# Earlier start of the first expert pair: selection built straight from the PSUM counts, the first token gather split into smaller pieces in other PSUM banks, and the routing scratch repacked

A Trainium2 kernel in raw Bass, reviewed for correctness before it was run.

## The reference

~~~python
import jax, jax.numpy as jnp
from jax import lax
import numpy as np
D_MODEL = 1024
BATCH = 1
SEQ = 256
DEPTH = 1
CHUNK = 64
N_MEM = 256
EPS = 1e-6
ROPE_THETA = 10000.0
RET_HEADS = 4
RET_DK = 64
RET_DV = 128
SWA_HEADS = 4
SWA_KV_HEADS = 2
SWA_DH = 64
SWA_WINDOW = 128
SWA_WIN_CHUNKS = SWA_WINDOW // CHUNK
MEM_HEADS = 4
MEM_DH = 64
N_EXPERTS = 32
TOP_K = 4
D_EXPERT = D_MODEL
SWIGLU_LIMIT = 7.0
SWIGLU_ALPHA = 1.702
MOE_BLOCK = 256
RET_QK_W = RET_HEADS * RET_DK
RET_V_W = RET_HEADS * RET_DV
SWA_Q_W = SWA_HEADS * SWA_DH
SWA_KV_W = SWA_KV_HEADS * SWA_DH
MEM_Q_W = MEM_HEADS * MEM_DH
MEM_KV_W = 2 * MEM_HEADS * MEM_DH
MIX_WIDTH = RET_V_W + SWA_Q_W + MEM_Q_W
IN_SPLITS = (RET_QK_W, RET_QK_W, RET_V_W, RET_V_W, SWA_Q_W, SWA_KV_W, SWA_KV_W, MEM_Q_W)
IN_WIDTH = RET_QK_W * 2 + RET_V_W * 2 + SWA_Q_W + SWA_KV_W * 2 + MEM_Q_W
kernel_name = "hybrid_retention_swa_memory_moe_block"
def rms_norm(x, g):
    xf = x.astype(jnp.float32)
    y = xf * lax.rsqrt(jnp.mean(xf * xf, axis=-1, keepdims=True) + EPS)
    return (y * g.astype(jnp.float32)).astype(x.dtype)
def rope_tables(positions, dim):
    inv = ROPE_THETA ** (-jnp.arange(0, dim, 2, dtype=jnp.float32) / dim)
    ang = positions.astype(jnp.float32)[..., None] * inv
    return jnp.cos(ang), jnp.sin(ang)
def apply_rope(x, cos, sin):
    x1, x2 = jnp.split(x.astype(jnp.float32), 2, axis=-1)
    c = cos[:, :, None, :]
    s = sin[:, :, None, :]
    return jnp.concatenate([x1 * c - x2 * s, x2 * c + x1 * s], axis=-1).astype(x.dtype)
def retention(q, k, v, g, positions):
    B, S = q.shape[0], q.shape[1]
    nc = S // CHUNK
    f32 = jnp.float32
    cos, sin = rope_tables(positions, RET_DK)
    q = apply_rope(q, cos, sin).astype(f32)
    k = apply_rope(k, cos, sin).astype(f32) * (RET_DK ** -0.5)
    log_gamma = jnp.log1p(-(2.0 ** (-5.0 - jnp.arange(RET_HEADS, dtype=f32))))
    idx = jnp.arange(CHUNK, dtype=f32)
    intra = jnp.exp(log_gamma[:, None, None] * jnp.abs(idx[:, None] - idx[None, :]))
    q_dec = jnp.exp(log_gamma[:, None] * (idx + 1.0)[None, :]).T
    k_dec = jnp.exp(log_gamma[:, None] * (CHUNK - 1.0 - idx)[None, :]).T
    chunk_dec = jnp.exp(log_gamma * CHUNK)
    qc = q.reshape(B, nc, CHUNK, RET_HEADS, RET_DK)
    kc = k.reshape(B, nc, CHUNK, RET_HEADS, RET_DK)
    vc = v.astype(f32).reshape(B, nc, CHUNK, RET_HEADS, RET_DV)
    scores = jnp.einsum('bnihd,bnjhd->bnhij', qc, kc) * intra
    o_intra = jnp.einsum('bnhij,bnjhe->bnihe', scores, vc)
    kv = jnp.einsum('bnjhd,bnjhe->bnhde', kc * k_dec[None, None, :, :, None], vc)
    def step(state, kv_n):
        return state * chunk_dec[None, :, None, None] + kv_n, state
    _, prev = lax.scan(step, jnp.zeros((B, RET_HEADS, RET_DK, RET_DV), f32), jnp.moveaxis(kv, 1, 0))
    prev = jnp.moveaxis(prev, 0, 1)
    o_inter = jnp.einsum('bnihd,bnhde->bnihe', qc * q_dec[None, None, :, :, None], prev)
    o = (o_intra + o_inter).reshape(B, S, RET_HEADS, RET_DV)
    o = o * lax.rsqrt(jnp.mean(o * o, axis=-1, keepdims=True) + EPS)
    o = jax.nn.silu(g.astype(f32)) * o
    return o.reshape(B, S, RET_V_W).astype(v.dtype)
def sliding_window_attention(q, k, v, q_gain, k_gain, sinks, positions):
    B, S = q.shape[0], q.shape[1]
    nc = S // CHUNK
    grp = SWA_HEADS // SWA_KV_HEADS
    f32 = jnp.float32
    cos, sin = rope_tables(positions, SWA_DH)
    q = apply_rope(rms_norm(q, q_gain), cos, sin)
    k = apply_rope(rms_norm(k, k_gain), cos, sin)
    qc = q.astype(f32).reshape(B, nc, CHUNK, SWA_KV_HEADS, grp, SWA_DH)
    kc = k.astype(f32).reshape(B, nc, CHUNK, SWA_KV_HEADS, SWA_DH)
    vc = v.astype(f32).reshape(B, nc, CHUNK, SWA_KV_HEADS, SWA_DH)
    pad = SWA_WIN_CHUNKS - 1
    pw = ((0, 0), (pad, 0), (0, 0), (0, 0), (0, 0))
    kp = jnp.pad(kc, pw)
    vp = jnp.pad(vc, pw)
    kb = jnp.concatenate([kp[:, w:w + nc] for w in range(SWA_WIN_CHUNKS)], axis=2)
    vb = jnp.concatenate([vp[:, w:w + nc] for w in range(SWA_WIN_CHUNKS)], axis=2)
    logits = jnp.einsum('bnihgd,bnjhd->bnhgij', qc, kb) * (SWA_DH ** -0.5)
    key_chunk = (jnp.arange(nc)[:, None] - pad
                 + (jnp.arange(SWA_WIN_CHUNKS * CHUNK) // CHUNK)[None, :])
    valid = key_chunk >= 0
    logits = jnp.where(valid[None, :, None, None, None, :], logits, -jnp.inf)
    sink = sinks.astype(f32).reshape(SWA_KV_HEADS, grp)[None, None, :, :, None, None]
    m = jnp.maximum(jnp.max(logits, axis=-1, keepdims=True), sink)
    p = jnp.exp(logits - m)
    attn = p / (jnp.sum(p, axis=-1, keepdims=True) + jnp.exp(sink - m))
    o = jnp.einsum('bnhgij,bnjhd->bnihgd', attn, vb)
    return o.reshape(B, S, SWA_Q_W).astype(v.dtype)
def memory_attention(q, mk, mv, q_gain, k_gain):
    B, S = q.shape[0], q.shape[1]
    f32 = jnp.float32
    qn = rms_norm(q, q_gain).astype(f32)
    kn = rms_norm(mk, k_gain).astype(f32)
    logits = jnp.einsum('bshd,bmhd->bhsm', qn, kn) * (MEM_DH ** -0.5)
    attn = jax.nn.softmax(logits, axis=-1)
    o = jnp.einsum('bhsm,bmhd->bshd', attn, mv.astype(f32))
    return o.reshape(B, S, MEM_Q_W).astype(mv.dtype)
def moe_ffn(h, w_router, b_router, w_up, b_up, w_down, b_down):
    B, S, D = h.shape
    T = B * S
    TK = T * TOP_K
    ht = h.reshape(T, D)
    logits = (ht @ w_router + b_router).astype(jnp.float32)
    top_val, top_idx = lax.top_k(logits, TOP_K)
    gates = jax.nn.softmax(top_val, axis=-1)
    flat_e = top_idx.reshape(TK).astype(jnp.int32)
    flat_t = jnp.arange(TK, dtype=jnp.int32) // TOP_K
    flat_g = gates.reshape(TK)
    order = jnp.argsort(flat_e)
    se = flat_e[order]
    counts = jnp.zeros((N_EXPERTS,), jnp.int32).at[flat_e].add(1)
    starts = jnp.cumsum(counts) - counts
    padded = ((counts + MOE_BLOCK - 1) // MOE_BLOCK) * MOE_BLOCK
    pad_ends = jnp.cumsum(padded)
    pad_starts = pad_ends - padded
    dest = pad_starts[se] + (jnp.arange(TK, dtype=jnp.int32) - starts[se])
    n_rows = ((TK + MOE_BLOCK - 1) // MOE_BLOCK) * MOE_BLOCK + N_EXPERTS * MOE_BLOCK
    n_blocks = n_rows // MOE_BLOCK
    row_tok = jnp.full((n_rows,), T, jnp.int32).at[dest].set(flat_t[order])
    row_gate = jnp.zeros((n_rows,), jnp.float32).at[dest].set(flat_g[order])
    block_e = jnp.minimum(
        jnp.searchsorted(pad_ends, jnp.arange(n_blocks, dtype=jnp.int32) * MOE_BLOCK, side='right'),
        N_EXPERTS - 1).astype(jnp.int32)
    h_pad = jnp.concatenate([ht, jnp.zeros((1, D), ht.dtype)], axis=0)
    def expert_block(args):
        e, tok, gate = args
        xb = h_pad[tok]
        hu = xb @ w_up[e] + b_up[e]
        x_glu, x_lin = jnp.split(hu, 2, axis=-1)
        x_glu = jnp.minimum(x_glu, SWIGLU_LIMIT)
        x_lin = jnp.clip(x_lin, -SWIGLU_LIMIT, SWIGLU_LIMIT)
        act = x_glu * jax.nn.sigmoid(SWIGLU_ALPHA * x_glu) * (x_lin + 1.0)
        y = act @ w_down[e] + b_down[e]
        return y * gate[:, None].astype(y.dtype)
    y = lax.map(expert_block, (block_e, row_tok.reshape(n_blocks, MOE_BLOCK),
                               row_gate.reshape(n_blocks, MOE_BLOCK)))
    out = jax.ops.segment_sum(y.reshape(n_rows, D), row_tok, num_segments=T + 1)[:T]
    return out.reshape(B, S, D).astype(h.dtype)
def setup_inputs(seed: int = 0) -> dict:
    key = jax.random.key(seed)
    ks = jax.random.split(key, 24)
    f32 = jnp.float32
    nrm = lambda k, shape, s: jax.random.normal(k, shape, f32) * s
    gain = lambda k, shape: 1.0 + 0.02 * jax.random.normal(k, shape, f32)
    x = jax.random.normal(ks[0], (BATCH, SEQ, D_MODEL), f32)
    mem = jax.random.normal(ks[1], (BATCH, N_MEM, D_MODEL), f32)
    offsets = jax.random.randint(ks[2], (BATCH, 1), 0, 64, dtype=jnp.int32) * CHUNK
    positions = (offsets + jnp.arange(SEQ, dtype=jnp.int32)[None, :]).astype(jnp.int32)
    return {
        "x": x,
        "mem": mem,
        "positions": positions,
        "g_mix": gain(ks[3], (DEPTH, D_MODEL)),
        "g_mem": gain(ks[4], (DEPTH, D_MODEL)),
        "w_in": nrm(ks[5], (DEPTH, D_MODEL, IN_WIDTH), D_MODEL ** -0.5),
        "w_mem_kv": nrm(ks[6], (DEPTH, D_MODEL, MEM_KV_W), D_MODEL ** -0.5),
        "swa_q_gain": gain(ks[7], (DEPTH, SWA_DH)),
        "swa_k_gain": gain(ks[8], (DEPTH, SWA_DH)),
        "swa_sinks": nrm(ks[9], (DEPTH, SWA_HEADS), 0.5),
        "mem_q_gain": gain(ks[10], (DEPTH, MEM_DH)),
        "mem_k_gain": gain(ks[11], (DEPTH, MEM_DH)),
        "w_out": nrm(ks[12], (DEPTH, MIX_WIDTH, D_MODEL), MIX_WIDTH ** -0.5),
        "g_ffn": gain(ks[13], (DEPTH, D_MODEL)),
        "w_router": nrm(ks[14], (DEPTH, D_MODEL, N_EXPERTS), D_MODEL ** -0.5),
        "b_router": nrm(ks[15], (DEPTH, N_EXPERTS), 0.01),
        "w_up": nrm(ks[16], (DEPTH, N_EXPERTS, D_MODEL, 2 * D_EXPERT), D_MODEL ** -0.5),
        "b_up": nrm(ks[17], (DEPTH, N_EXPERTS, 2 * D_EXPERT), 0.01),
        "w_down": nrm(ks[18], (DEPTH, N_EXPERTS, D_EXPERT, D_MODEL), D_EXPERT ** -0.5),
        "b_down": nrm(ks[19], (DEPTH, N_EXPERTS, D_MODEL), 0.01),
    }
def reference(x, mem, positions, g_mix, g_mem, w_in, w_mem_kv, swa_q_gain, swa_k_gain, swa_sinks,
              mem_q_gain, mem_k_gain, w_out, g_ffn, w_router, b_router, w_up, b_up, w_down, b_down):
    B, S = x.shape[0], x.shape[1]
    split_at = []
    acc = 0
    for w in IN_SPLITS[:-1]:
        acc += w
        split_at.append(acc)
    for l in range(DEPTH):
        h = rms_norm(x, g_mix[l])
        proj = h @ w_in[l]
        rq, rk, rv, rg, sq, sk, sv, mq = jnp.split(proj, split_at, axis=-1)
        mkv = rms_norm(mem, g_mem[l]) @ w_mem_kv[l]
        mk, mv = jnp.split(mkv, 2, axis=-1)
        n_mem = mem.shape[1]
        o_ret = retention(rq.reshape(B, S, RET_HEADS, RET_DK), rk.reshape(B, S, RET_HEADS, RET_DK),
                          rv.reshape(B, S, RET_HEADS, RET_DV), rg.reshape(B, S, RET_HEADS, RET_DV),
                          positions)
        o_swa = sliding_window_attention(sq.reshape(B, S, SWA_HEADS, SWA_DH),
                                         sk.reshape(B, S, SWA_KV_HEADS, SWA_DH),
                                         sv.reshape(B, S, SWA_KV_HEADS, SWA_DH),
                                         swa_q_gain[l], swa_k_gain[l], swa_sinks[l], positions)
        o_mem = memory_attention(mq.reshape(B, S, MEM_HEADS, MEM_DH),
                                 mk.reshape(B, n_mem, MEM_HEADS, MEM_DH),
                                 mv.reshape(B, n_mem, MEM_HEADS, MEM_DH),
                                 mem_q_gain[l], mem_k_gain[l])
        x = x + jnp.concatenate([o_ret, o_swa, o_mem], axis=-1) @ w_out[l]
        x = x + moe_ffn(rms_norm(x, g_ffn[l]), w_router[l], b_router[l], w_up[l], b_up[l],
                        w_down[l], b_down[l])
    return x
_drawn_inputs = setup_inputs
def setup_inputs(seed=0):
    import zlib
    import numpy as np
    out = dict(_drawn_inputs(seed))
    spreads = {}
    factors = {'g_mem': 7.977,
     'swa_q_gain': 19.191,
     'swa_k_gain': 27.685,
     'swa_sinks': 8.0,
     'mem_q_gain': 6.196,
     'mem_k_gain': 5.577,
     'b_up': 36.727,
     'b_down': 42.49,
     'g_ffn': 4.505,
     'b_router': 7.242}
    for name, (base, spread) in spreads.items():
        noise = np.random.default_rng([zlib.crc32(name.encode()), seed]).standard_normal(out[name].shape)
        drawn = base * np.exp(spread * noise) if base else spread * noise
        out[name] = __import__('jax').numpy.asarray(drawn.astype(out[name].dtype))
    for name, factor in factors.items():
        out[name] = (out[name] * factor).astype(out[name].dtype)
    return out
~~~

## The kernel before

This version passed the check below.

Parts that the change does not touch are left out, as marked.

~~~python
from contextlib import ExitStack
import numpy as np
import concourse.bass as bass
from concourse import mybir
P = 128
CHUNK = 64
EPS = 1e-6
ROPE_THETA = 10000.0
RET_HEADS, RET_DV = 4, 128
SWA_HEADS, SWA_KV_HEADS = 4, 2
MEM_HEADS = 4
DH = 64
TOP_K = 4
LIMIT = 7.0
ALPHA = 1.702
SCALE = DH ** -0.5
MASKED = -1e30
FAR = 1e9
GONE = 3.0e38
SLOTS = 64
RING = 12
SLOT_COLS = 4096
# ... lines 23 to 25 left out
ALU = mybir.AluOpType
ACT = mybir.ActivationFunctionType
AX_X = mybir.AxisListType.X
TWO_PI_HI = 6.28125
TWO_PI_MID = float(np.float32(np.round((2 * np.pi - TWO_PI_HI) * 2.0 ** 20) / 2.0 ** 20))
TWO_PI_LO = float(np.float32(2 * np.pi - TWO_PI_HI - TWO_PI_MID))
ROUND = 12582912.0
PI = float(np.float32(np.pi)) - 2.0 ** -22
CONST_WIDTHS = {"ident": P, "iota": SLOTS, "half": 2, "row": 18, "before": P, "inv": DH // 2, "band": 6, "dist": 3 * P}
CONST_AT = {}
CONST_COLS = 0
# ... lines 37 to 39 left out
KEPT_CONSTS, EARLY_CONSTS, NARROW_CONSTS = CONST_AT["row"][1], CONST_AT["before"][1], CONST_AT["band"][1]
ROW_WIDTHS = {"swa_q": DH, "swa_k": DH, "mem_q": DH, "mem_k": DH, "sinks": SWA_HEADS, "b_router": 32}
ROW_AT = {}
ROW_COLS = 0
# ... lines 44 to 46 left out
GAIN_ROWS = ROW_AT["sinks"][0]
def shape_constants(n_experts):
# ... lines 49 to 67 left out
    put("before", p[:, None] < p[None, :])
    put("half", np.broadcast_to(np.arange(2), (P, 2)))
    pair = np.arange(18) % (n_experts // 2)
    put("row", p[:, None] % n_experts - 2.0 * pair[None, :])
    return c
def layer_kernel(nc, x, mem, x_turned, mem_turned, positions, w_mq, w_in, w_mem_kv, small_params, w_out_rows, w_router, w_moe, b_up,
                 b_down, constants, out):
    _, S, D = x.shape
    E = w_router.shape[2]
    F = b_up.shape[2] // 2
    TILES = S // P
    KD = D // P
    KF = F // P
    PAIRS = E // 2
    BLOCKS = S // SLOTS
    N = 512
    MQ_BANKS = RV_BANKS = RET_O_BANKS = (2, 7)
    MIXED_BANKS = (0, 1, 3, 4)
    HEAD_BANKS = (5, 6, 0, 1)
    RET_BANKS = (2, 7, 3, 4)
    H2_BANKS, H2_LAST = (2, 7, 5, 6), 3
    ROUTE_BANKS, COUNT_BANKS = (2, 5), (2, 4)
    FIRST_GATHER_BANKS, GATHER_BANKS = (6, 3, 7, 7), (3, 1)
    DOWN_BANKS, TURN_BANKS, BACK_BANK = (0, 2), (0, 1), 2
    RESULT_BANKS = (4, 5, 6, 7)
    assert (S, D, F, E) == (256, 1024, 1024, P // 4) and mem.shape[1] == S
    MIX_CHUNKS = 8
    UP_CHUNKS = KD
    DOWN_CHUNKS = KF // 2
    PAIR_CHUNKS = UP_CHUNKS + DOWN_CHUNKS
    TWOS = PAIR_CHUNKS // 2
    assert RING == PAIR_CHUNKS
    FIRST_ORDER = (0, 1, 4, 5, 2, 3, 6, 7, 8, 9, 10, 11)
    SECOND_PIECES = {0: (0, 1, 2), **{j: (0, 2, 4) for j in range(1, 6)}}
    THIRD_PIECES = (0, 1, 2, 4)
    LATE_SLOT = 10
    LATE_PIECES = ((2048, 4096), (0, 1024), (1024, 2048))
    TWO_LOADS = [int(sum(1 + (len(LATE_PIECES) - 1 if j == LATE_SLOT else j == LATE_SLOT + 1) + (len(SECOND_PIECES[j]) - 1 if j in SECOND_PIECES else 1)
                         for j in (2 * d, 2 * d + 1))) for d in range(TWOS)]
    BDOWN_PAIR = 8
    WIDE = (4, 12)
    FIRST_PIECES = (0, 1, 2, 4, KD)
    GAIN_COLS = 3 * KD
    FILLING = 8
    with ExitStack() as ctx:
        def sb(name, shape, dt=F32):
            return ctx.enter_context(nc.sbuf_tensor(name, shape, dt))
        def sem(name):
            return ctx.enter_context(nc.semaphore(name))
        psum = ctx.enter_context(nc.psum_tensor("psum", [P, 8, N], F32))
# ... lines 118 to 120 left out
        at = [RING * SLOT_COLS]
        def carve(cols):
            at[0] += cols
            assert at[0] < everything.shape[1]
# ... lines 125 to 144 left out
        sel_and_gated = carve(2 * TILES * P)
        sel, gated = (tiles(a) for a in (sel_and_gated[:, 0:TILES * P], sel_and_gated[:, TILES * P:]))
        back_cols = carve(TILES * P)
        back = tiles(back_cols)
        expert_start = at[0]
        XT_cols, early_half, sig = carve(KD * P), carve(KF * P + D), carve(N)
        actT_cols, Y = early_half[:, 0:KF * P], early_half[:, KF * P:]
        XT, actT = (a.rearrange("p (k s) -> p k s", k=KD) for a in (XT_cols, actT_cols))
        glu, lin = Y[:, 0:N], Y[:, N:2 * N]
        def borrowed(buffer, *widths):
            at, parts = 0, []
            for n in widths:
                parts.append(buffer[:, at:at + n])
                at += n
            assert at <= buffer.shape[1]
            return parts
        angle, cos2, sin2, cosr, sinr, pos_f = borrowed(XT_cols, 4 * TILES * (DH // 2), *[TILES * DH] * 4, TILES)
        angle = angle.rearrange("p (a t n) -> p a t n", a=4, t=TILES)
        cos2, sin2, cosr, sinr = (tiles(a) for a in (cos2, sin2, cosr, sinr))
        pos_i = pos_f.bitcast(I32)
        wr, = borrowed(back_cols, KD * E)
        gain_rows, = borrowed(actT_cols, GAIN_ROWS)
        router, narrow_const, late_rows = borrowed(sig, TILES * E * 5 + SLOTS, NARROW_CONSTS - EARLY_CONSTS, ROW_COLS - GAIN_ROWS)
        wr = wr.rearrange("p (k e) -> p k e", k=KD)
        logits, chosen, spared, powers, spots = (tiles(router[:, i * TILES * E:(i + 1) * TILES * E]) for i in range(5))
        iota_one = router[:, TILES * E * 5:]
        ones, before = borrowed(sel_and_gated[:, TILES * P:], P, P)
        small, = borrowed(gatesT_cols, 256)
        dist, = borrowed(Y, CONST_COLS - NARROW_CONSTS)
        swa_gain, = borrowed(sig, 6 * DH)
        swa_gain = swa_gain.rearrange("p (h d) -> p h d", h=6)
        w_mq_sb, mem_sb = taken(0, KD * 256, TILES * D)
        w_mq_sb = w_mq_sb.rearrange("p (k n) -> p k n", k=KD)
        mem_sb = mem_sb.rearrange("p (t d) -> p t d", t=TILES)
        w_group = [everything[:, n * SLOT_COLS:(n + 1) * SLOT_COLS] for n in (1, 2, 3, 9)]
        w_mem = everything[:, 10 * SLOT_COLS:11 * SLOT_COLS]
        memT_cols, mv, decay = taken(5, KD * S, 512, RET_HEADS * 3 * P)
        rv, retP_cols, rqk, rkT = taken(6, 1024, RET_HEADS * 3 * P, 1024, 512)
# ... lines 183 to 207 left out
        used = [0]
        def cols(n):
            used[0] += n
            assert used[0] <= small.shape[1]
            return small[:, used[0] - n:used[0]]
        ss_mem, rs_mem = cols(TILES), cols(TILES)
        ss_x, rs_x = cols(TILES), cols(TILES)
        ss_mk, rs_mk = cols(8), cols(8)
        ss_mq, rs_mq = cols(8), cols(8)
        ss_s, rs_s = cols(12), cols(12)
        ss_ret, rs_ret = cols(8), cols(8)
        ss_half = cols(5)
        mem_max, mem_neg, mem_sum, mem_inv = cols(8), cols(8), cols(8), cols(8)
        swa_max, swa_neg, swa_sum, swa_sink, swa_inv = cols(8), cols(8), cols(8), cols(8), cols(8)
        minus_half = cols(16)
        posf = cols(TILES)
        top_v = cols(32).rearrange("p (t j) -> p t j", t=TILES)
        top_neg, top_sum, top_inv = cols(TILES), cols(TILES), cols(TILES)
        top_g = cols(8).rearrange("p (t j) -> p t j", t=TILES)
        count_f = cols(1)
        def constant(name):
            lo, hi = CONST_AT[name]
            return const[:, lo:hi] if hi <= KEPT_CONSTS else narrow_const[:, lo - EARLY_CONSTS:hi - EARLY_CONSTS]
        def parameter(name):
            lo, hi = ROW_AT[name]
            return gain_rows[:, lo:hi] if hi <= GAIN_ROWS else late_rows[:, lo - GAIN_ROWS:hi - GAIN_ROWS]
        ident = constant("ident")
        ones_ready = sem("ones_ready")
        const_in, x_in, mem_in = (
            sem("const_in"), [sem("x_in0"), sem("x_in1")], [sem("mem_in0"), sem("mem_in1")])
        params_in, router_in = sem("params_in"), sem("router_in")
        xT_in, memT_in = [sem(f"xT_in{i}") for i in range(len(FIRST_PIECES) - 1)], sem("memT_in")
        swa_w_in = [sem(f"swa_w_in{i}") for i in range(len(FIRST_PIECES) - 1)]
        expert_biases_in, out_written = sem("expert_biases_in"), sem("out_written")
        w_mq_in, w_mem_in = sem("w_mq_in"), sem("w_mem_in")
# ... lines 243 to 274 left out
        cat_mem, cat_swa, ret_gated, ret_turned, cat_ret = (
            sem("cat_mem"), sem("cat_swa"), sem("ret_gated"), sem("ret_turned"), sem("cat_ret"))
        x2_half, h2_half, h2T_half, xt_first = sem("x2_half"), sem("h2_half"), sem("h2T_half"), sem("xt_first")
        mixed, x2_ready = sem("mixed"), sem("x2_ready")
        h2_turned, h2T_ready, routed, top_ready, top_exp = (
            sem("h2_turned"), sem("h2T_ready"), sem("routed"), sem("top_ready"), sem("top_exp"))
        chosen_ready, gates_ready, placed, count_ready = (
            sem("chosen_ready"), sem("gates_ready"), sem("placed"), sem("count_ready"))
        gates_turned, counted = sem("gates_turned"), sem("counted")
        sel_first = sem("sel_first")
        sel_ready, gated_ready, whose_ready = sem("sel_ready"), sem("gated_ready"), sem("whose_ready")
        biased, gathered, xt_ready = sem("biased"), sem("gathered"), sem("xt_ready")
        gathered_two = sem("gathered_two")
        glu_ready, lin1_ready = sem("glu_ready"), sem("lin1_ready")
        sig_ready, act_ready = sem("sig_ready"), sem("act_ready")
        up_done = sem("up_done")
        up_read = sem("up_read")
        gatesT_ready, bdown_used = sem("gatesT_ready"), sem("bdown_used")
        gated_turned, back_ready = sem("gated_turned"), sem("back_ready")
        act_turned, actT_ready = sem("act_turned"), sem("actT_ready")
        y_half = sem("y_half")
        down_half, y_ready, combined, y_added = sem("down_half"), sem("y_ready"), sem("combined"), sem("y_added")
        def pair_used(q):
            return q * PAIR_CHUNKS + (MIX_CHUNKS + PAIR_CHUNKS)
        def last_half_in(n, i):
# ... lines 300 to 303 left out
        def overflowing(eng):
            eng.wait_ge(count_ready, 1)
            return eng.value_load(count_i[0:1, 0:1], min_val=0, max_val=S) > SLOTS
        def further_blocks(eng, pair):
            with eng.Fori(0, BLOCKS - 1) as b:
# ... lines 309 to 313 left out
        def _(sp):
# ... lines 315 to 319 left out
            for t in range(TILES):
                sp.dma_start(xy[:, t], x[0, t * P:(t + 1) * P, :]).then_inc(x_in[t], 16)
            sp.dma_start(pos_i, positions).then_inc(const_in, 16)
            sp.dma_start(gain_rows, small_params[:, 0:GAIN_ROWS]).then_inc(params_in, 16)
            sp.dma_start(late_rows, small_params[:, GAIN_ROWS:]).then_inc(params_in, 16)
            sp.dma_start(slots[0][:, 0:2048], w_mq).then_inc(w_mq_in, 16)
            sp.dma_start(memT_cols, mem_turned.rearrange("p k n -> p (k n)")).then_inc(memT_in, 16)
# ... lines 327 to 329 left out
            sp.dma_start(const, constants[:, 0:KEPT_CONSTS]).then_inc(const_in, 16)
            sp.dma_start(before, constants[:, KEPT_CONSTS:EARLY_CONSTS]).then_inc(const_in, 16)
            sp.dma_start(narrow_const, constants[:, EARLY_CONSTS:NARROW_CONSTS]).then_inc(const_in, 16)
            sp.dma_start(dist, constants[:, NARROW_CONSTS:]).then_inc(const_in, 16)
            for n in range(3):
                sp.dma_start(w_group[n], w_in[n]).then_inc(w_group_in[n], 16)
# ... lines 336 to 407 left out
            def pair(q, p, single=0, begun=(0, 0, 0)):
                for d in range(TWOS):
                    if d < single:
                        for i, done in enumerate((two_in[d], odd_in[d])):
                            if i >= begun[d]:
                                wait_used(q, 2 * d + i)
                                sp.dma_start(slots[2 * d + i], chunk(q * PAIR_CHUNKS + 2 * d + i)).then_inc(done, 16)
                    else:
                        wait_used(q, 2 * d + 1)
# ... lines 417 to 426 left out
            def pair_before_last():
                q = PAIRS - 2
                for i, done in enumerate((two_in[0], odd_in[0])):
                    wait_used(q, i)
                    sp.dma_start(slots[i], chunk(q * PAIR_CHUNKS + i)).then_inc(done, 16)
                for d in range(1, TWOS - 2):
                    wait_used(q, 2 * d + 1)
                    sp.dma_start(two_slots[d], two_of_pair(q, d)).then_inc(two_in[d], 16)
                    credit(d)
                for j, done in zip(range(UP_CHUNKS, PAIR_CHUNKS), (two_in[4], odd_in[4], two_in[5], quarters_in[0])):
                    wait_used(q, j)
                    sp.dma_start(slots[j], chunk(q * PAIR_CHUNKS + j)).then_inc(done, 16)
                for arrived in (tenth_half_in, *quarters_in[1:]):
                    sp.sem_inc(arrived, 16)
            def last_pair():
                q = PAIRS - 1
                for j in range(UP_CHUNKS):
                    wait_used(q, j)
                    done = (odd_in if j % 2 else two_in)[j // 2]
                    sp.dma_start(slots[j], chunk(q * PAIR_CHUNKS + j)).then_inc(done, 16)
                for n in range(2):
                    for i in range(DOWN_CHUNKS):
# ... lines 449 to 453 left out
                        for k, done in enumerate(arrived):
                            first = n * SLOT_COLS // 2 + k * size
                            part = slice(first, first + size)
                            sp.dma_start(slots[j][:, part], chunk(q * PAIR_CHUNKS + j)[:, part]).then_inc(done, 16)
            def store_result():
                for n in range(2):
# ... lines 460 to 478 left out
        def _(pool):
# ... lines 480 to 485 left out
            step(nc.gpsimd.memset(minus_half, -0.5))
            def root(name, summed, done, ss, rs, width):
                n = ss.shape[1]
                pool.wait_ge(summed, done)
                step(nc.gpsimd.tensor_scalar(ss, ss, 1.0 / width, EPS, ALU.mult, ALU.add))
                nc.gpsimd.tensor_tensor(rs, ss, minus_half[:, 0:n], ALU.pow).then_inc(rstd[name], 1)
# ... lines 492 to 501 left out
            for t in range(TILES):
                last = 2 + t
                if t == 1:
                    pool.wait_ge(squares["ffn"], 4)
                    step(nc.gpsimd.tensor_tensor(ss_half[:, 1:2], ss_half[:, 1:2], ss_half[:, 3:4], ALU.add))
                    last = 4
                pool.wait_ge(squares["ffn"], last + 1)
                step(nc.gpsimd.tensor_tensor(ss_half[:, t:t + 1], ss_half[:, t:t + 1], ss_half[:, last:last + 1], ALU.add))
                nc.gpsimd.tensor_tensor(rs_ffn[:, t:t + 1], ss_half[:, t:t + 1], minus_half[:, 0:1], ALU.pow
                                        ).then_inc(rstd["ffn"], 1)
        @block.scalar
        def _(act):
# ... lines 514 to 634 left out
            def pair(q, bdown=False):
                for i in range(2):
                    act.wait_ge(glu_ready, 2 * q + (i + 1))
                    nc.scalar.activation(sig, glu, ACT.Sigmoid, scale=ALPHA).then_inc(sig_ready, 1)
                    if i == 0:
                        act.wait_ge(gated_turned, q + 1)
# ... lines 641 to 669 left out
        def _(dve):
            V = nc.vector
            count = [0]
            def step(ins):
                count[0] += 1
                ins.then_inc(dve_step, 1)
                dve.wait_ge(dve_step, count[0])
            def turned_gain(dst, src, gain0, k0, kn, n):
                g = norm_gain[:, gain0 + k0:gain0 + k0 + kn].unsqueeze(2).to_broadcast([P, kn, n])
                return V.tensor_tensor(dst, src.rearrange("p (k n) -> p k n", k=kn), g, ALU.mult)
            for i, k in enumerate(reversed(range(KD))):
                if i in FIRST_PIECES:
                    dve.wait_ge(xT_in[FIRST_PIECES.index(i)], 16)
                V.tensor_scalar(hT[:, k], hT[:, k], norm_gain[:, k:k + 1], None, ALU.mult).then_inc(hT_ready, 1)
            dve.wait_ge(const_in, 16 * 5)
            step(V.tensor_copy(posf, pos_i))
# ... lines 686 to 706 left out
            for t in range(TILES):
                V.tensor_scalar(cosr[:, t], cos2[:, t], rs_x[:, t:t + 1], None, ALU.mult)
                last = V.tensor_scalar(sinr[:, t], sin2[:, t], rs_x[:, t:t + 1], None, ALU.mult)
            last.then_inc(rotation_ready, 1)
            def heads(a, n):
                return a.rearrange("p (h d) -> p h d", h=n)
            def per_head(a, n, width=DH):
                return a.unsqueeze(2).to_broadcast([P, n, width])
            def over_heads(a, n):
                return a.unsqueeze(1).to_broadcast([P, n, a.shape[1]])
            def head_sums(name, src, ss, done, n):
                dve.wait_ge(squares[name], done)
                V.tensor_reduce(ss, heads(src, n), AX_X, ALU.add).then_inc(sums[name], 1)
            def normed(dst, src, rs, row_rs, n):
                step(V.tensor_scalar(rs, rs, row_rs, None, ALU.mult))
# ... lines 722 to 812 left out
            def add_mixed(c):
# ... lines 814 to 816 left out
                for lo, hi, ready in parts:
                    part = xy[:, t, n * N + lo:n * N + hi]
                    V.tensor_tensor(part, psum[:, MIXED_BANKS[c], lo:hi], part, ALU.add).then_inc(ready, 1)
            def take_h2(c):
                i, t = c // 2, c % 2
                if c == 3:
                    dve.wait_ge(h2_half, 1)
                    turned_gain(hT[:, 4:6, t * P:(t + 1) * P], psum[:, H2_BANKS[c], 0:2 * P], 2 * KD, 4, 2, P
                                ).then_inc(h2T_half, 1)
                    dve.wait_ge(h2_turned, c + 1)
                    turned_gain(hT[:, 6:8, t * P:(t + 1) * P], psum[:, H2_LAST, 0:2 * P], 2 * KD, 6, 2, P
                                ).then_inc(h2T_ready, 1)
                    return
                dve.wait_ge(h2_turned, c + 1)
                turned_gain(hT[:, 4 * i:4 * i + 4, t * P:(t + 1) * P], psum[:, H2_BANKS[c]], 2 * KD, 4 * i, 4, P
                            ).then_inc(h2T_ready, 1)
            def choose(t):
                dve.wait_ge(routed, t + 1)
                dve.wait_ge(rstd["ffn"], t + 1)
                step(V.scalar_tensor_tensor(out=logits[:, t], in0=psum[:, ROUTE_BANKS[t], 0:E], scalar=rs_ffn[:, t:t + 1],
                                            in1=parameter("b_router"), op0=ALU.mult, op1=ALU.add))
                step(V.max(top_v[:, t, 0:8], logits[:, t]))
                step(V.match_replace(spared[:, t], top_v[:, t].rearrange("p (a b) -> p a b", b=8)[:, :, 0:TOP_K],
                                     logits[:, t], -GONE))
                V.tensor_scalar(chosen[:, t], spared[:, t], -GONE, None, ALU.is_equal).then_inc(chosen_ready, 1)
                V.tensor_scalar(top_neg[:, t:t + 1], top_v[:, t, 0:1], -1.0, None, ALU.mult).then_inc(top_ready, 1)
            def weigh(t):
                dve.wait_ge(top_exp, t + 1)
                step(V.reciprocal(top_inv[:, t:t + 1], top_sum[:, t:t + 1]))
                V.scalar_tensor_tensor(out=gates[:, t], in0=powers[:, t], scalar=top_inv[:, t:t + 1], in1=chosen[:, t],
                                       op0=ALU.mult, op1=ALU.mult).then_inc(gates_ready, 1)
            def build_whose(p):
                V.tensor_scalar(whose.rearrange("p (e s) -> p e s", e=2),
                                constant("half").unsqueeze(2).to_broadcast([P, 2, SLOTS]), constant("row")[:, bass.ds(p, 1)], None,
                                ALU.is_equal).then_inc(whose_ready, 1)
            def place_and_select(t):
                dve.wait_ge(placed, t + 1)
                step(V.scalar_tensor_tensor(out=spots[:, t], in0=psum[:, COUNT_BANKS[t], 64:64 + E], scalar=1.0,
                                            in1=chosen[:, t], op0=ALU.add, op1=ALU.mult))
                for e in range(2):
                    last = V.tensor_scalar(sel[:, t, e * SLOTS:(e + 1) * SLOTS], iota_one, spots[:, t, e:e + 1],
                                           rs_ffn[:, t:t + 1], ALU.is_equal, ALU.mult)
                last.then_inc((sel_first, sel_ready)[t], 1)
            V.memset(top_v[:, :, 8:8 + TOP_K], GONE)
            V.tensor_scalar(iota_one, constant("iota"), 1.0, None, ALU.add)
            build_whose(0)
            add_mixed(0)
            add_mixed(1)
            take_h2(0)
            take_h2(1)
            add_mixed(2)
            take_h2(2)
            choose(0)
            place_and_select(0)
            add_mixed(3)
            take_h2(3)
            weigh(0)
# ... lines 874 to 876 left out
            def build_sel(q):
                for t in range(TILES):
                    for e in range(2):
                        last = V.tensor_scalar(sel[:, t, e * SLOTS:(e + 1) * SLOTS], constant("iota"),
                                               place[:, t, bass.ds(2 * q + e, 1)], rs_ffn[:, t:t + 1],
                                               ALU.is_equal, ALU.mult)
                last.then_inc(sel_ready, 1)
            def build_gated(q, p):
                for t in range(TILES):
                    for e in range(2):
                        last = V.tensor_scalar(gated[:, t, e * SLOTS:(e + 1) * SLOTS], constant("iota"),
                                               place[:, t, bass.ds(2 * q + e, 1)], gates[:, t, bass.ds(2 * p + e, 1)],
                                               ALU.is_equal, ALU.mult)
                last.then_inc(gated_ready, 1)
            def take_gathered(q, i, banks=GATHER_BANKS):
                dve.wait_ge(gathered, 2 * q + (i + 1))
                turned_gain(XT[:, 4 * i:4 * i + 4], psum[:, banks[i]], 2 * KD, 4 * i, 4, P).then_inc(xt_ready, 1)
            for b in range(BLOCKS):
                last = V.tensor_scalar(place[:, :, b * E:(b + 1) * E], spots, -1.0 - b * SLOTS, None, ALU.add)
            step(last)
            weigh(1)
            dve.wait_ge(gathered_two, 1)
            turned_gain(XT[:, 0:2], psum[:, FIRST_GATHER_BANKS[0], 0:2 * P], 2 * KD, 0, 2, P).then_inc(xt_first, 1)
            dve.wait_ge(gathered, 1)
            turned_gain(XT[:, 2:4], psum[:, FIRST_GATHER_BANKS[1], 2 * P:4 * P], 2 * KD, 2, 2, P).then_inc(xt_ready, 1)
            dve.wait_ge(counted, 1)
            step(V.tensor_reduce(count_f, psum[:, 4, 256:256 + E], AX_X, ALU.max))
            V.tensor_copy(count_i, count_f[0:1]).then_inc(count_ready, 1)
            take_gathered(0, 1, FIRST_GATHER_BANKS[2:])
            def pair(q, p, first=False):
                if not first:
                    for i in range(2):
                        take_gathered(q, i)
                build_sel(q + 1)
                if not first:
                    dve.wait_ge(back_ready, q)
                build_gated(q, p)
                for i in range(2):
                    dve.wait_ge(up_done, 4 * q + (2 * i + 1))
                    V.tensor_scalar(glu, psum[:, i], LIMIT, None, ALU.min).then_inc(glu_ready, 1)
                    dve.wait_ge(up_done, 4 * q + (2 * i + 2))
                    V.tensor_scalar(lin, psum[:, 2 + i], LIMIT, -LIMIT, ALU.min, ALU.max).then_inc(up_read, 1)
                    dve.wait_ge(up_read, 2 * q + (i + 1))
                    V.scalar_tensor_tensor(out=lin, in0=lin, scalar=1.0, in1=glu, op0=ALU.add, op1=ALU.mult
                                           ).then_inc(lin1_ready, 1)
                    dve.wait_ge(lin1_ready, 2 * q + (i + 1))
                    dve.wait_ge(sig_ready, 2 * q + (i + 1))
                    V.tensor_tensor(sig, lin, sig, ALU.mult).then_inc(act_ready, 1)
                    if i == 0:
                        dve.wait_ge(act_ready, 2 * q + 1)
                        dve.wait_ge(biased, q + 1)
                        build_whose(p + 1)
            def add_result(done):
                for c in range(4):
                    n, t = c // 2, c % 2
                    dve.wait_ge(combined, done - 3 + c)
                    part = xy[:, t, n * N:(n + 1) * N]
                    V.tensor_tensor(part, psum[:, RESULT_BANKS[c]], part, ALU.add).then_inc(y_added, 1)
            pair(0, 0, first=True)
            with dve.Fori(1, PAIRS) as q:
# ... lines 937 to 943 left out
        def _(pe):
# ... lines 945 to 966 left out
            for t in range(TILES):
# ... lines 968 to 972 left out
                mm.then_inc(mkv_done, 1)
            def project(n, t, b, done, steps=range(KD), used=0):
                pe.wait_ge(w_group_in[n], 16)
                for k in steps:
# ... lines 977 to 980 left out
                if k == KD - 1:
                    mm.then_inc(done, 1)
            project(0, 0, 3, rqk_done, used=3)
            project(0, 1, 4, rqk_done)
            pe.wait_ge(mq_ready, 1)
            project(1, 0, RV_BANKS[0], rv_done, used=1)
            def turn_heads(src, b, groups, done):
                for g in range(groups):
                    for t in range(TILES):
                        c = g * 256 + t * P
                        mm = turn(psum[:, b, c:c + P], src(t, g))
                mm.then_inc(done, 1)
            pe.wait_ge(const_in, 16 * 5)
            pe.wait_ge(mk_ready, 2)
# ... lines 995 to 1129 left out
            def count(t):
                here = psum[:, COUNT_BANKS[t], 64:64 + E]
                if t == 1:
                    pe.matmul(here, ones, chosen[:, 0], start=True, stop=False)
                pe.wait_ge(chosen_ready, t + 1)
                pe.matmul(here, before, chosen[:, t], start=t == 0, stop=True).then_inc(placed, 1)
            pe.wait_ge(swaPT_ready, 4)
            pe.wait_ge(w_out_in[0], 16)
# ... lines 1138 to 1164 left out
            def bias(p, banks, start=False):
# ... lines 1166 to 1169 left out
                return mm
            def gather(q, ks=range(KD), banks=GATHER_BANKS):
                pe.wait_ge(sel_ready, q + 1)
                for k in ks:
                    c = (k % 4) * P
                    for t in range(TILES):
                        mm = pe.matmul(psum[:, banks[k // 4], c:c + P], xy[:, t, k * P:(k + 1) * P], sel[:, t],
                                       start=t == 0, stop=t == TILES - 1)
                    if k % 4 == 3:
                        mm.then_inc(gathered, 1)
            def gather_first(t, ks, done=None):
                pe.wait_ge((sel_first, sel_ready)[t], 1)
                for k in ks:
                    c = (k % 4) * P
                    mm = pe.matmul(psum[:, FIRST_GATHER_BANKS[k // 2], c:c + P], xy[:, t, k * P:(k + 1) * P], sel[:, t],
                                   start=t == 0 and k == ks[0], stop=t == 1, skip_group_check=True)
                if t == 1:
                    mm.then_inc(done, 1)
            gather_first(0, range(2))
            gather_first(0, range(2, KD // 2))
            count(1)
            pe.wait_ge(expert_biases_in, 16 * 4)
            pe.wait_ge(whose_ready, 1)
            bias(0, (0, 2), start=True)
            gather_first(1, range(2), gathered_two)
            gather_first(1, range(2, KD // 2), gathered)
            def count_all():
                pe.matmul(psum[:, 4, 256:256 + E], ones, chosen[:, 0], start=True, stop=False)
                pe.matmul(psum[:, 4, 256:256 + E], ones, chosen[:, 1], start=False, stop=True).then_inc(counted, 1)
            def turn_gates():
                pe.wait_ge(count_ready, 1)
                pe.wait_ge(gates_ready, TILES)
                for t in range(TILES):
                    mm = turn(psum[0:E, 4, t * P:(t + 1) * P], gates[:, t])
                mm.then_inc(gates_turned, 1)
            def combine(q, cs=range(4), start=False):
                pe.wait_ge(back_ready, q + 1)
                for c in cs:
                    n, t = c // 2, c % 2
                    pe.wait_ge(y_ready, 2 * q + (n + 1))
# ... lines 1210 to 1225 left out
            def wait_chunk(q, j, first, second=False):
                if first:
                    if j % 2 == 0:
                        pe.wait_ge(two_in[j // 2], 16 * (len(LATE_PIECES) + 2) if j == LATE_SLOT else 32)
                elif j % 2 == 0:
                    pieces = 0 if j or second else len(THIRD_PIECES) - 2
# ... lines 1232 to 1263 left out
            def pair(q, p, first=False, second=False, bdown=False, next_too=False, last_one=False, own=False):
                half = UP_CHUNKS // 2
                order = FIRST_ORDER[:UP_CHUNKS] if first else range(UP_CHUNKS)
                if not first:
# ... lines 1268 to 1275 left out
                    bias(p, (0, 2), start=True)
                    pe.wait_ge(xt_ready, 2 * q + (2 if at_once else 1))
                    if at_once:
                        bias(p, (1, 3), start=True).then_inc(biased, 1)
                for place, j in enumerate(order):
                    if j == 2 and (second or last_one):
                        if second:
                            gather(q, range(KD // 2, KD))
                        combine(q - 1, (2, 3) if second else range(4), start=second)
                        pe.wait_ge(xt_ready, 2 * q + 2)
                        bias(p, (1, 3), start=True).then_inc(biased, 1)
                    if first and j == 0:
                        pe.wait_ge(xt_first, 1)
                    elif first and j == 1:
                        pe.wait_ge(xt_ready, 1)
                    elif first and j == 2:
                        pe.wait_ge(xt_ready, 2)
                    if j == UP_CHUNKS - 1:
                        if first:
# ... lines 1295 to 1303 left out
                    for i in range(1 if first and j == 0 else 2):
# ... lines 1305 to 1307 left out
                        for part in range(2):
                            bank = j // half + 2 * part
                            for e in range(2):
                                r = e * SLOTS
                                column = (2 * part + e) * N
                                mm = pe.matmul(psum[r:r + SLOTS, bank], XT[:, k, r:r + SLOTS],
                                               weights[i][:, column:column + N],
                                               start=first and k == 0 and j >= half,
                                               stop=k == KD - 1, skip_group_check=True)
                                if place > 0 and order[place - 1] == half - 1 and i + part + e == 0:
                                    mm.then_inc(slot_used, 1)
                            if (first or second) and j == 0 and i + part == 0:
                                mm.then_inc(half_used, 1)
                            if last and i == 1:
                                mm.then_inc(up_done, 1)
                        if i == 0 and (first and j in SECOND_PIECES and j > 0 or second and j == 0):
                            mm.then_inc(half_used, 1)
                        if first and i == 0 and j == half + 1:
                            gather_first(0, range(KD // 2, KD))
                            gather_first(1, range(KD // 2, KD), gathered)
                        elif first and i == 0 and j == 1:
                            count_all()
                        elif first and i == 0 and j == 2:
                            turn_gates()
                    if not last:
                        mm.then_inc(slot_used, 1)
                    if first and j == half - 2:
                        pe.wait_ge(early_half_in, 16)
                        for part in range(2):
                            for e in range(2):
                                r = e * SLOTS
                                column = (2 * part + e) * N
                                pe.matmul(psum[r:r + SLOTS, 2 * part], XT[:, 1, r:r + SLOTS],
                                          early_half[:, column:column + N], start=False, stop=False,
                                          skip_group_check=True)
                pe.wait_ge(back_ready, q + 1)
                if last_one:
                    last_down(q)
                    return
                for i in range(DOWN_CHUNKS):
                    if i == 1:
# ... lines 1349 to 1351 left out
                    if next_too and i == 1:
                        pe.wait_ge(up_read, 2 * q + 2)
                        gather(q + 1, range(KD // 2))
                    elif next_too and i == 2:
                        gather(q + 1, range(KD // 2, KD))
                    last = i == DOWN_CHUNKS - 1
# ... lines 1358 to 1419 left out
def kernel(**inputs):
# ... lines 1421 to 1439 left out
    args = [nc.dram_tensor(f"in_{name}", a.shape, mybir.dt.from_np(a.dtype), kind="ExternalInput").ap()
            for name, a in arrays.items()]
    out = nc.dram_tensor("out_0", arrays["x"].shape, F32, kind="ExternalOutput").ap()
# ... lines 1443 to 1446 left out
~~~

## The change

The change shortens the path from routing to the first expert matmul. `place_and_select` now compares the plain `iota` with the counts in PSUM and multiplies by a precomputed `rs_chosen` (row scale times the chosen flag), so it needs neither `spots` nor the shifted `iota_one`, and `iota_one` is dropped from the scratch. The first gather is issued as row 0, then rows 2 and 3, with row 1 put off until the up-projection has begun. The gathers move to banks 1, 3 and 4, and `count_all` moves later because bank 4 is now shared.

~~~diff
--- before.py
+++ after.py
@@ -86,9 +86,10 @@
     HEAD_BANKS = (5, 6, 0, 1)
     RET_BANKS = (2, 7, 3, 4)
     H2_BANKS, H2_LAST = (2, 7, 5, 6), 3
     ROUTE_BANKS, COUNT_BANKS = (2, 5), (2, 4)
-    FIRST_GATHER_BANKS, GATHER_BANKS = (6, 3, 7, 7), (3, 1)
+    FIRST_ROWS = (0,), (2, 3)
+    FIRST_GATHER_BANKS, GATHER_BANKS = (1, 4, 3, 3, 4, 4, 4, 4), (3, 1)
     DOWN_BANKS, TURN_BANKS, BACK_BANK = (0, 2), (0, 1), 2
     RESULT_BANKS = (4, 5, 6, 7)
     assert (S, D, F, E) == (256, 1024, 1024, P // 4) and mem.shape[1] == S
     MIX_CHUNKS = 8
@@ -163,12 +164,11 @@
         cos2, sin2, cosr, sinr = (tiles(a) for a in (cos2, sin2, cosr, sinr))
         pos_i = pos_f.bitcast(I32)
         wr, = borrowed(back_cols, KD * E)
         gain_rows, = borrowed(actT_cols, GAIN_ROWS)
-        router, narrow_const, late_rows = borrowed(sig, TILES * E * 5 + SLOTS, NARROW_CONSTS - EARLY_CONSTS, ROW_COLS - GAIN_ROWS)
+        router, narrow_const, late_rows = borrowed(sig, TILES * E * 5, NARROW_CONSTS - EARLY_CONSTS, ROW_COLS - GAIN_ROWS)
         wr = wr.rearrange("p (k e) -> p k e", k=KD)
         logits, chosen, spared, powers, spots = (tiles(router[:, i * TILES * E:(i + 1) * TILES * E]) for i in range(5))
-        iota_one = router[:, TILES * E * 5:]
         ones, before = borrowed(sel_and_gated[:, TILES * P:], P, P)
         small, = borrowed(gatesT_cols, 256)
         dist, = borrowed(Y, CONST_COLS - NARROW_CONSTS)
         swa_gain, = borrowed(sig, 6 * DH)
@@ -223,8 +223,9 @@
         posf = cols(TILES)
         top_v = cols(32).rearrange("p (t j) -> p t j", t=TILES)
         top_neg, top_sum, top_inv = cols(TILES), cols(TILES), cols(TILES)
         top_g = cols(8).rearrange("p (t j) -> p t j", t=TILES)
+        rs_chosen = cols(2 * TILES).rearrange("p (t e) -> p t e", t=TILES)
         count_f = cols(1)
         def constant(name):
             lo, hi = CONST_AT[name]
             return const[:, lo:hi] if hi <= KEPT_CONSTS else narrow_const[:, lo - EARLY_CONSTS:hi - EARLY_CONSTS]
@@ -283,9 +284,9 @@
         gates_turned, counted = sem("gates_turned"), sem("counted")
         sel_first = sem("sel_first")
         sel_ready, gated_ready, whose_ready = sem("sel_ready"), sem("gated_ready"), sem("whose_ready")
         biased, gathered, xt_ready = sem("biased"), sem("gathered"), sem("xt_ready")
-        gathered_two = sem("gathered_two")
+        gathered_part = sem("gathered_part")
         glu_ready, lin1_ready = sem("glu_ready"), sem("lin1_ready")
         sig_ready, act_ready = sem("sig_ready"), sem("act_ready")
         up_done = sem("up_done")
         up_read = sem("up_read")
@@ -839,8 +840,10 @@
                 step(V.match_replace(spared[:, t], top_v[:, t].rearrange("p (a b) -> p a b", b=8)[:, :, 0:TOP_K],
                                      logits[:, t], -GONE))
                 V.tensor_scalar(chosen[:, t], spared[:, t], -GONE, None, ALU.is_equal).then_inc(chosen_ready, 1)
                 V.tensor_scalar(top_neg[:, t:t + 1], top_v[:, t, 0:1], -1.0, None, ALU.mult).then_inc(top_ready, 1)
+                dve.wait_ge(chosen_ready, t + 1)
+                step(V.tensor_scalar(rs_chosen[:, t], chosen[:, t, 0:2], rs_ffn[:, t:t + 1], None, ALU.mult))
             def weigh(t):
                 dve.wait_ge(top_exp, t + 1)
                 step(V.reciprocal(top_inv[:, t:t + 1], top_sum[:, t:t + 1]))
                 V.scalar_tensor_tensor(out=gates[:, t], in0=powers[:, t], scalar=top_inv[:, t:t + 1], in1=chosen[:, t],
@@ -850,16 +853,16 @@
                                 constant("half").unsqueeze(2).to_broadcast([P, 2, SLOTS]), constant("row")[:, bass.ds(p, 1)], None,
                                 ALU.is_equal).then_inc(whose_ready, 1)
             def place_and_select(t):
                 dve.wait_ge(placed, t + 1)
+                for e in range(2):
+                    last = V.tensor_scalar(sel[:, t, e * SLOTS:(e + 1) * SLOTS], constant("iota"),
+                                           psum[:, COUNT_BANKS[t], 64 + e:65 + e], rs_chosen[:, t, e:e + 1],
+                                           ALU.is_equal, ALU.mult)
+                last.then_inc((sel_first, sel_ready)[t], 1)
                 step(V.scalar_tensor_tensor(out=spots[:, t], in0=psum[:, COUNT_BANKS[t], 64:64 + E], scalar=1.0,
                                             in1=chosen[:, t], op0=ALU.add, op1=ALU.mult))
-                for e in range(2):
-                    last = V.tensor_scalar(sel[:, t, e * SLOTS:(e + 1) * SLOTS], iota_one, spots[:, t, e:e + 1],
-                                           rs_ffn[:, t:t + 1], ALU.is_equal, ALU.mult)
-                last.then_inc((sel_first, sel_ready)[t], 1)
             V.memset(top_v[:, :, 8:8 + TOP_K], GONE)
-            V.tensor_scalar(iota_one, constant("iota"), 1.0, None, ALU.add)
             build_whose(0)
             add_mixed(0)
             add_mixed(1)
             take_h2(0)
@@ -894,16 +897,17 @@
             for b in range(BLOCKS):
                 last = V.tensor_scalar(place[:, :, b * E:(b + 1) * E], spots, -1.0 - b * SLOTS, None, ALU.add)
             step(last)
             weigh(1)
-            dve.wait_ge(gathered_two, 1)
-            turned_gain(XT[:, 0:2], psum[:, FIRST_GATHER_BANKS[0], 0:2 * P], 2 * KD, 0, 2, P).then_inc(xt_first, 1)
-            dve.wait_ge(gathered, 1)
-            turned_gain(XT[:, 2:4], psum[:, FIRST_GATHER_BANKS[1], 2 * P:4 * P], 2 * KD, 2, 2, P).then_inc(xt_ready, 1)
+            for i, (ks, done) in enumerate(zip((*FIRST_ROWS, (1,)), (xt_first, xt_ready, xt_first))):
+                dve.wait_ge(gathered if i == 2 else gathered_part, 1 if i == 2 else i + 1)
+                k, kn = ks[0], len(ks)
+                turned_gain(XT[:, k:k + kn], psum[:, FIRST_GATHER_BANKS[k], k * P:(k + kn) * P], 2 * KD, k, kn, P
+                            ).then_inc(done, 1)
             dve.wait_ge(counted, 1)
             step(V.tensor_reduce(count_f, psum[:, 4, 256:256 + E], AX_X, ALU.max))
             V.tensor_copy(count_i, count_f[0:1]).then_inc(count_ready, 1)
-            take_gathered(0, 1, FIRST_GATHER_BANKS[2:])
+            take_gathered(0, 1, FIRST_GATHER_BANKS[3:])
             def pair(q, p, first=False):
                 if not first:
                     for i in range(2):
                         take_gathered(q, i)
@@ -1180,21 +1184,22 @@
             def gather_first(t, ks, done=None):
                 pe.wait_ge((sel_first, sel_ready)[t], 1)
                 for k in ks:
                     c = (k % 4) * P
-                    mm = pe.matmul(psum[:, FIRST_GATHER_BANKS[k // 2], c:c + P], xy[:, t, k * P:(k + 1) * P], sel[:, t],
+                    mm = pe.matmul(psum[:, FIRST_GATHER_BANKS[k], c:c + P], xy[:, t, k * P:(k + 1) * P], sel[:, t],
                                    start=t == 0 and k == ks[0], stop=t == 1, skip_group_check=True)
                 if t == 1:
                     mm.then_inc(done, 1)
-            gather_first(0, range(2))
-            gather_first(0, range(2, KD // 2))
+            for ks in FIRST_ROWS:
+                gather_first(0, ks)
             count(1)
             pe.wait_ge(expert_biases_in, 16 * 4)
             pe.wait_ge(whose_ready, 1)
             bias(0, (0, 2), start=True)
-            gather_first(1, range(2), gathered_two)
-            gather_first(1, range(2, KD // 2), gathered)
+            for ks, done in zip(FIRST_ROWS, (gathered_part, gathered_part)):
+                gather_first(1, ks, done)
             def count_all():
+                pe.wait_ge(xt_first, 2)
                 pe.matmul(psum[:, 4, 256:256 + E], ones, chosen[:, 0], start=True, stop=False)
                 pe.matmul(psum[:, 4, 256:256 + E], ones, chosen[:, 1], start=False, stop=True).then_inc(counted, 1)
             def turn_gates():
                 pe.wait_ge(count_ready, 1)
@@ -1322,18 +1327,23 @@
                                 mm.then_inc(up_done, 1)
                         if i == 0 and (first and j in SECOND_PIECES and j > 0 or second and j == 0):
                             mm.then_inc(half_used, 1)
                         if first and i == 0 and j == half + 1:
+                            pe.wait_ge(count_ready, 1)
                             gather_first(0, range(KD // 2, KD))
                             gather_first(1, range(KD // 2, KD), gathered)
                         elif first and i == 0 and j == 1:
+                            gather_first(0, (1,))
+                            gather_first(1, (1,), gathered)
+                        elif first and i == 0 and j == half:
                             count_all()
                         elif first and i == 0 and j == 2:
                             turn_gates()
                     if not last:
                         mm.then_inc(slot_used, 1)
                     if first and j == half - 2:
                         pe.wait_ge(early_half_in, 16)
+                        pe.wait_ge(xt_first, 2)
                         for part in range(2):
                             for e in range(2):
                                 r = e * SLOTS
                                 column = (2 * part + e) * N
~~~

## The check

The check is the build for the chip, then a run in the instruction-level simulator with its race detector on. The run must end, and the outputs must be finite and agree with the reference within bounds. The ways it can end:

A. it passes
B. a data race: two accesses to the same memory (SBUF, PSUM or DRAM) that nothing orders, a PSUM bank conflict among them
C. a semaphore race: a wait that different increments can meet, or an increment or clear that is not ordered with a wait and can change what the wait sees
D. deadlock or hang: instructions wait on each other for ever, whether the build finds the cycle, the simulator stops, or the run times out
E. NaN or inf turns up in an output or on the way
F. wrong values: finite, but they differ from the reference by more than the check allows
G. a read of memory that was never written or still holds another tile's data, or an access out of bounds
H. the build refuses the kernel: no space, an operand or instruction that the hardware rules do not allow, or a check of the builder such as low-precision accumulation
I. the chip stops the program with an error

## The review, before the run

**Selection numerics.** For a chosen token, the old test `iota + 1 == count + 1` equals the new `iota == count`. For an unchosen token `rs_chosen` is 0, so the row is zero as before. `rs_chosen` waits on `chosen_ready` and is built under `step`. Its 4 columns take `small` to about 226 of 256. Its last read precedes `count_ready`, which `turn_gates` awaits before `gatesT` can overwrite `small`. Safe.

**Counts read after the selection increment.** `spots` now reads PSUM after `sel_first`/`sel_ready` fire.
- Bank 2: `bias(0, (0, 2), start=True)` follows `count(1)`, which waits for `chosen_ready` 2. DVE reaches that only after the `step` on `spots[:, 0]`. Ordered.
- Bank 4: the row 1 gather comes after `pe.wait_ge(xt_ready, 1)`, which DVE raises after `spots[:, 1]`. Ordered.

**Bank 1.** `add_mixed(1)` precedes `sel_first`. The up matmul with `start` at j=4 follows the wait on `xt_first` 1. Safe.

**Bank 3.** Rows 2 and 3 are read before `xt_ready` 1, which PE awaits at j=1. Safe.

**Bank 4.**
- Row 1 (columns 128:256) is read before `xt_first` 2, and `count_all` waits for that.
- Rows 4 to 7 wait for `count_ready`, after DVE has reduced the counts.
- `turn_gates` at j=2 follows `xt_ready` 2.
- Each `start` clears written-bits only after the earlier contents have been read.

**Semaphores.** `gathered_part` reaches 2, `gathered` 2, `xt_first` 2 and `xt_ready` 2, and each wait matches. At j=4, i=1 uses `XT[:, 1]`, and `count_all` between i=0 and i=1 has waited for `xt_first` 2. The `early_half` block waits explicitly. `count_all` (j=4) precedes the `count_ready` wait (j=5), so there is no cycle.

**Bank index.** `FIRST_GATHER_BANKS[3:]` at i=1 gives entry 4, bank 4. Correct.

**Scratch layout in `sig`: least trust.** Two separate `borrowed(sig, ...)` calls lay views over the same buffer from column 0. `borrowed` checks only that each call fits.
- Before: `router` is 2·32·5 + 64 = 384 columns, so `narrow_const` starts at 384. The other view, `swa_gain, = borrowed(sig, 6 * DH)`, is exactly 0:384. They are disjoint.
- After: `router` is 320 columns. `narrow_const` (inv 32 + band 6) is 320:358. `late_rows` (sinks 4 + b_router 32) is 358:394. `swa_gain` is still 0:384.

So the sixth head of `swa_gain`, columns 320:384, now lies on `inv`, `band`, `sinks` and the first 22 entries of `b_router`. The 64 `iota_one` columns were the padding that kept them apart.

Both DMAs into those columns are issued early by SP. `swa_gain` must be filled after `params_in`, because its gain rows arrive on that semaphore. It is needed for sliding-window attention, which precedes mixing and routing. `choose` reads `parameter("b_router")` long after that, and nothing reloads it.

If the last head holds the key gain, its values are near 27.7. Experts 0 to 21 then get a bias of about 27 in place of roughly ±0.07, while experts 22 to 31 keep theirs. Router logits have a spread of about 4.5, so the last ten experts are almost never picked. `sinks` and `band` would also hold gains where the sinks and, it seems, the window mask belong. `inv` is probably read before the overwrite, since the rotary angles come first on DVE.

Everything stays finite: the softmaxes subtract a maximum, and overflow blocks handle more than 64 tokens per expert. The result would be far outside tolerance.

The doubt is whether the detector objects first. The code that fills `swa_gain` is not shown. `over_heads` is defined in the DVE section after the rotation tables, which suggests a DVE write after the `const_in` wait. That would order it with both DMAs. If another engine fills it, it could race the `inv` read or the `narrow_const` load.

Chances: A 4%, B 10%, C 1%, D 2%, E 2%, F 78%, G 1%, H 1%, I 1%.

Forecast: F

## The result

The version gave wrong values.

~~~text
output 0 (1, 256, 1024): relative error 6.780e-01 (under 2e-2 is asked for); farthest at (0, 244, 1016): -24.671728134155273 for 34.140663146972656
~~~

## The repair

A later version passed the same check. Against the failing version:

~~~diff
--- before.py
+++ after.py
@@ -159,19 +159,19 @@
                 at += n
             assert at <= buffer.shape[1]
             return parts
         angle, cos2, sin2, cosr, sinr, pos_f = borrowed(XT_cols, 4 * TILES * (DH // 2), *[TILES * DH] * 4, TILES)
         angle = angle.rearrange("p (a t n) -> p a t n", a=4, t=TILES)
         cos2, sin2, cosr, sinr = (tiles(a) for a in (cos2, sin2, cosr, sinr))
         pos_i = pos_f.bitcast(I32)
         wr, = borrowed(back_cols, KD * E)
         gain_rows, = borrowed(actT_cols, GAIN_ROWS)
-        router, narrow_const, late_rows = borrowed(sig, TILES * E * 5, NARROW_CONSTS - EARLY_CONSTS, ROW_COLS - GAIN_ROWS)
+        router, narrow_const, late_rows = borrowed(sig, 6 * DH, NARROW_CONSTS - EARLY_CONSTS, ROW_COLS - GAIN_ROWS)
         wr = wr.rearrange("p (k e) -> p k e", k=KD)
         logits, chosen, spared, powers, spots = (tiles(router[:, i * TILES * E:(i + 1) * TILES * E]) for i in range(5))
         ones, before = borrowed(sel_and_gated[:, TILES * P:], P, P)
         small, = borrowed(gatesT_cols, 256)
         dist, = borrowed(Y, CONST_COLS - NARROW_CONSTS)
         swa_gain, = borrowed(sig, 6 * DH)
         swa_gain = swa_gain.rearrange("p (h d) -> p h d", h=6)
         w_mq_sb, mem_sb = taken(0, KD * 256, TILES * D)
         w_mq_sb = w_mq_sb.rearrange("p (k n) -> p k n", k=KD)
~~~

## Why

**The fault.** Removing `iota_one` also shortened the first view of `sig`:

`router, narrow_const, late_rows = borrowed(sig, TILES * E * 5, NARROW_CONSTS - EARLY_CONSTS, ROW_COLS - GAIN_ROWS)`

`borrowed` lays its parts end to end from column 0. It asserts only that one call fits its buffer. A second call starts at column 0 of the same buffer: `swa_gain, = borrowed(sig, 6 * DH)`. Nothing compares the two calls.

**The arithmetic.** `TILES` is 2, `E` is 32 and `DH` is 64, and `sig` has 512 columns. The widths in `CONST_WIDTHS` make `narrow_const` 38 columns: `inv` 32 and `band` 6. `late_rows` is 36 columns: `sinks` 4 and `b_router` 32.

| | passing version | failing version |
|---|---|---|
| `router` | 0:384 | 0:320 |
| `narrow_const` | 384:422 | 320:358 |
| `late_rows` | 422:458 | 358:394 |
| `swa_gain` | 0:384 | 0:384 |

Of the three parts in the passing version, `swa_gain` shares columns only with `router`, which holds the later routing scratch. In the failing version its last 64 columns, 320:384, also cover all of `narrow_const`, all four `sinks` and the first 22 columns of `b_router`.

**How wrong values follow.** SP loads `late_rows` and `narrow_const` by DMA near the start. `swa_gain` is an on-chip buffer of six 64-wide head gains for sliding-window attention. One set of bytes cannot hold both, so whichever is written last is what later readers of either view see.

If the gains are written last, gains replace `inv`, `band`, `sinks` and 22 router biases. `choose` then adds `parameter("b_router")` to the logits and can pick the wrong experts. All these bytes are written and finite; the run ended and only the comparison failed, with a relative error of `6.780e-01`.

**The repair.** Its only changed line puts `6 * DH` in place of `TILES * E * 5`. The later parts return to 384:422 and 422:458, clear of `swa_gain`. The five routing tensors still use the first 320 columns. This cures the overlap.

Nothing else in the repair differs. The PSUM selection, `rs_chosen`, the split gather, the bank moves and the later `count_all` all stay, and the repaired version passes. None of them caused the failure.

**Not settled.** The code that fills and reads `swa_gain`, and the uses of `band` and `sinks`, are left out above. So which view overwrote which, and how much of the error comes from attention and how much from routing, is not shown.

## On a chip

Yes, the chip would give wrong output too: the views name the same SBUF columns, so one set of values replaces the other whatever executes the kernel. This rests on the code's column arithmetic; no chip run is shown.

## The review in hindsight

The review was right, and the step that decided it was comparing the two `borrowed(sig, ...)` calls with numbers. It found `router` shrinking to 320 columns while `swa_gain` stayed at 0:384, and saw that "the 64 `iota_one` columns were the padding that kept them apart". The one-line repair restores exactly that 384.

It also cleared the parts of the change that looked riskiest: the PSUM counts read after the selection increment, banks 1, 3 and 4, and the semaphore totals. The repaired version keeps all of these and passes.

Its account of the damage goes further than the evidence. That the gains land on top of the biases, that the last head carries the key gain near 27.7, and that experts 22 to 31 are starved depend on code left out above. The review marked part of this with "if", and the run does not separate these effects. The forecast did not need them: it needed that both views hold values still to be read over the same span of the run, for then one of the two is wrong, and that the detector does not object first.

## What to carry to other kernels

When several views are laid over one buffer by separate calls, removing or shrinking a part moves everything after it in that call. Write out the column range of every view of the buffer before and after, and compare the ranges across calls, because a check that each call fits says nothing about overlap between calls. A scratch region that looks unused may be the padding that keeps a long-lived constant clear of another view. Such an overlap can hold finite, written data, and here it showed only as wrong values at the output.
